# A change to a kernel

A Trainium2 kernel in Tile. Each change is traced through the code before it is run; then its result is given, and at the end why.

## The inputs

From the reference program:

~~~python
D_MODEL = 1024
BATCH = 1
SEQ = 512
DEPTH = 1
CHUNK = 64
Q_BLOCK = 128
EPS = 1e-6
D_FF = 2816
N_MOD = 9
GDN_HEADS = 4
GDN_DK = 128
GDN_DV = 128
CONV_K = 4
MLA_HEADS = 4
MLA_NOPE = 128
MLA_ROPE = 64
MLA_V = 128
MLA_Q_LORA = 384
MLA_KV_LORA = 256
ROPE_BASE = 10000.0
GDN_WIDTH = GDN_HEADS * GDN_DV
MLA_WIDTH = MLA_HEADS * MLA_V
MIX_WIDTH = GDN_WIDTH + MLA_WIDTH
IN_SPLITS = (GDN_HEADS * GDN_DK,
             GDN_HEADS * GDN_DK,
             GDN_WIDTH,
             GDN_WIDTH,
             GDN_HEADS,
             GDN_HEADS,
             MLA_Q_LORA,
             MLA_KV_LORA,
             MLA_ROPE)
N_IN = sum(IN_SPLITS)
IN_OFFSETS = tuple(int(o) for o in np.cumsum(IN_SPLITS)[:-1])
kernel_name = "hybrid_gdn_mla_macaron_adaln_block"
~~~

The reference program's inputs, by name, type and shape:

~~~text
x: float32 [1, 512, 1024]
c: float32 [1, 1024]
positions: int32 [1, 512]
w_ada: float32 [1, 1024, 9216]
b_ada: float32 [1, 9216]
ffn1_w_in: float32 [1, 1024, 5632]
ffn1_w_out: float32 [1, 2816, 1024]
w_in: float32 [1, 1024, 2760]
gdn_conv_w: float32 [1, 4, 1536]
gdn_a_log: float32 [1, 4]
gdn_dt_bias: float32 [1, 4]
gdn_norm_w: float32 [1, 128]
mla_q_norm_w: float32 [1, 384]
mla_w_uq: float32 [1, 384, 768]
mla_kv_norm_w: float32 [1, 256]
mla_w_ukv: float32 [1, 256, 1024]
qkn_q_nope: float32 [1, 128]
qkn_q_rope: float32 [1, 64]
qkn_k_nope: float32 [1, 128]
qkn_k_rope: float32 [1, 64]
mla_out_norm_w: float32 [1, 128]
w_out: float32 [1, 1024, 1024]
ffn2_w_in: float32 [1, 1024, 5632]
ffn2_w_out: float32 [1, 2816, 1024]
~~~

## The kernel

This version passes the check below. Parts that the changes do not touch are left out, as marked.

~~~python
import math
from contextlib import contextmanager
import numpy as np
import concourse.bass as bass
import concourse.tile as tile
from concourse import mybir
from concourse.masks import make_identity
from concourse._compat import with_exitstack
F32 = mybir.dt.float32
F32R = mybir.dt.float32r
I32 = mybir.dt.int32
AF = mybir.ActivationFunctionType
# ... lines 13 to 26 left out
def drain(*gens):
    gens = list(gens)
    while gens:
# ... lines 30 to 32 left out
class Side:
    def __init__(self, wide=1):
        self.todo, self.open, self.wide, self.at = [], [], wide, 0
    def add(self, *gens):
        self.todo.extend(gens)
    def step(self, n=1):
        for _ in range(n):
            while len(self.open) < self.wide and self.todo:
                self.open.append(self.todo.pop(0))
            if not self.open:
                return
            self.at %= len(self.open)
            if next(self.open[self.at], "end") == "end":
                self.open.pop(self.at)
            else:
                self.at += 1
    def flush(self):
        while self.open or self.todo:
            self.step()
class Rates:
    def __init__(self, sides, rates):
        self.sides, self.rates, self.at = sides, rates, 0
    def step(self, n=1):
        self.at += n
        for side, r in zip(self.sides, self.rates):
            side.step(int(self.at * r + .01) - int((self.at - n) * r + .01))
class Block:
# ... lines 60 to 90 left out
    def traced(self):
# ... lines 92 to 94 left out
        found += every[next(k for k in reversed(range(len(every))) if every[k] is last) + 1:]
# ... lines 96 to 108 left out
    def matmuls_in_order(self, after=None):
        self.loose = set()
        with self.traced() as block:
            yield
        for i in block:
            if i.engine == mybir.EngineType.PE and i.name not in self.loose:
                if after:
                    self.follow(i, after)
                after = i.name
        self.last_mm = after
# ... lines 119 to 131 left out
    def rsqrt(self, v, n, y=None, t=None):
        nc = self.nc
        y = self.small(n, "ry", bufs=6) if y is None else y
# ... lines 135 to 137 left out
        t = self.small(n, "rt") if t is None else t
# ... lines 139 to 199 left out
    def prefetch(self, n):
        while len(self.ready) < n and self.specs:
# ... lines 202 to 514 left out
    def ffn1(self):
# ... lines 516 to 525 left out
        def units(f0, f1):
            for f in range(f0, f1):
                ps = []
                for _ in range(2):
# ... lines 530 to 532 left out
                    side.step()
                    ps.append(p)
                side.step(1)
                consts.step()
# ... lines 537 to 545 left out
    def down(self, act, gate, norm):
# ... lines 547 to 566 left out
        for t in range(last):
            if t == 1:
                self.masks()
            for i, _ in enumerate(parts(t, full)):
                side.step((2, 1, 2)[i])
# ... lines 572 to 712 left out
    def ffn2_rest(self, ps):
# ... lines 714 to 722 left out
        tasks, fill = {}, {}
# ... lines 724 to 734 left out
        def down(k0, m, start, rate):
# ... lines 736 to 763 left out
            for t in range(KT):
                for k in range(m):
                    fill.setdefault(at(t * m + k), []).append(lambda t=t, k=k: k_step(t, k))
# ... lines 767 to 845 left out
        for s in range(0, stop + 13):
# ... lines 847 to 850 left out
            for go in fill.pop(s, []):
# ... lines 852 to 854 left out
        assert not fill
# ... lines 856 to 951 left out
    def masks(self):
# ... lines 953 to 958 left out
        g.affine_select(out=self.emask, in_=self.emask, pattern=[[1, P]], compare_op=ALU.is_ge, fill=-200.0, base=0,
                        channel_multiplier=-1)
        self.triu = next(room)
        g.affine_select(out=self.triu, in_=self.ones, pattern=[[1, P]], compare_op=ALU.is_ge, fill=0.0, base=0,
# ... lines 963 to 965 left out
        g.affine_select(out=dv, in_=self.ones.rearrange("p (j i) -> p j i", i=16), pattern=[[-16, 8], [0, 16]],
                        compare_op=ALU.is_ge, fill=0.0, base=0, channel_multiplier=1)
        g.affine_select(out=dv, in_=dv, pattern=[[16, 8], [0, 16]], compare_op=ALU.is_ge, fill=0.0, base=15,
# ... lines 969 to 971 left out
        g.affine_select(out=mv, in_=self.ones.rearrange("p (j i) -> p j i", i=16), pattern=[[-16, 8], [0, 16]],
                        compare_op=ALU.is_ge, fill=0.0, base=-16, channel_multiplier=1)
        g.affine_select(out=mv, in_=mv, pattern=[[16, 8], [0, 16]], compare_op=ALU.is_ge, fill=0.0, base=31,
# ... lines 975 to 981 left out
    def sincos(self, ang):
        nc, v = self.nc, self.nc.vector
        two_pi = 2.0 * math.pi
        cs, rest = [], two_pi
        for bits in (9, 20, 32, 44):
            c = math.floor(rest * 2.0 ** bits) / 2.0 ** bits
            cs.append(c)
            rest -= c
# ... lines 990 to 1034 left out
    def dense_units(self, n, side, steps, finish, tied=False):
        if tied:
            self.prefetch(2)
        for i in range(n):
            u, p = self.ready.pop(0) if tied else self.next_unit(), self.acc()
            for k in range(0, 8, 2):
                self.dense(p, u, self.h, k0=k, k1=k + 2)
                side.step(steps)
# ... lines 1043 to 1049 left out
    def latents(self, nb):
# ... lines 1051 to 1056 left out
        def gather(ps):
            parts, acc = [], None
            for p in ps:
# ... lines 1060 to 1062 left out
                if acc is None:
# ... lines 1064 to 1231 left out
    def squares(self, ft, keep=None):
        nc = self.nc
        ss = self.const([P, 16], s="l2")
        for p in range(NB):
# ... lines 1236 to 1238 left out
            if keep is not None:
# ... lines 1240 to 1325 left out
    def inverse(self, p):
# ... lines 1327 to 1339 left out
        py = self.aux()
# ... lines 1341 to 1352 left out
        py, y = self.aux(), self.slot(s="Y")
# ... lines 1354 to 1376 left out
        py, y = self.aux(), self.slot(s="Y")
# ... lines 1378 to 1389 left out
        self.inv[p] = un
    def solve(self, p, vT):
# ... lines 1392 to 1395 left out
        u = self.inv[p]
# ... lines 1397 to 1403 left out
            self.kd[p] = self.slot(s="kd")
            self.mul(h4(self.kd[p]), h4(kt), self.bc(self.kcd[:, c4], 4), nc.gpsimd)
        yield
        pu = self.aux()
        for h in range(4):
            nc.tensor.matmul(pu[:, hs(h)], u[:, hs(h)], vb[:, hs(h)], start=True, stop=True)
        self.us[p] = self.slot(s="uu")
        nc.scalar.copy(self.us[p], pu)
        yield
        if p == 0:
            self.wk[p] = True
            return
        pw = self.aux()
        for h in range(4):
            nc.tensor.matmul(pw[:, hs(h)], kbg[:, hs(h)], u[:, hs(h)], start=True, stop=True)
        self.wk[p] = self.slot(s="w")
        nc.scalar.copy(self.wk[p], pw)
    def recur(self, p):
        nc = self.nc
        h4 = lambda x: x.rearrange("p (h d) -> p h d", h=4)
        hs = lambda h: slice(h * P, (h + 1) * P)
        S, last = self.S, p == NB - 1
        ts = slice(p * P, (p + 1) * P)
        o = self.slot(s="o")
        if S is None:
            vn = self.us[p]
        else:
            pw = self.aux()
            for h in range(4):
                nc.tensor.matmul(pw[:, hs(h)], self.wk[p][:, hs(h)], S[:, hs(h)], start=True, stop=True)
            vn = self.slot(s="vn")
            nc.vector.tensor_tensor(out=vn, in0=self.us[p], in1=pw, op=ALU.subtract)
            if not last:
                sg = self.slot(s="Sg")
                self.mul(h4(sg), h4(S), self.bc(self.gl[:, 4 * p:4 * p + 4], 4), nc.gpsimd)
            pq = self.aux()
            for h in range(4):
                nc.tensor.matmul(pq[:, hs(h)], self.qT[h][:, ts], S[:, hs(h)], start=True, stop=True)
            for h in range(4):
                nc.scalar.activation(o[:, hs(h)], pq[:, hs(h)], AF.Copy, scale=self.eG[:, 4 * p + h:4 * p + h + 1])
        yield
        if not last:
            pst = self.aux()
            for h in range(4):
                nc.tensor.matmul(pst[:, hs(h)], self.kd[p][:, hs(h)], vn[:, hs(h)], start=True, stop=True)
            self.S = self.slot(s="S")
            if S is None:
                nc.vector.tensor_copy(self.S, pst)
            else:
                nc.vector.tensor_tensor(out=self.S, in0=sg, in1=pst, op=ALU.add)
        po = self.aux()
        for h in range(4):
            nc.tensor.matmul(po[:, hs(h)], self.qk[p][:, hs(h)], vn[:, hs(h)], start=True, stop=True)
        if S is None:
            nc.scalar.copy(o, po)
        else:
            nc.vector.tensor_tensor(out=o, in0=o, in1=po, op=ALU.add)
        self.o[p] = o
        yield
    def gated_out(self, p):
        nc = self.nc
        ss = self.small(4, "gs")
        self.head_squares(self.o[p], ss)
        ve = self.small(4, "ve")
        nc.vector.scalar_tensor_tensor(out=ve, in0=ss, scalar=1.0 / P, in1=self.oe[:, 4 * p:4 * p + 4], op0=ALU.mult,
                                       op1=ALU.add)
        r = self.rsqrt(ve, 4)
        yield
        on = self.head_scale(self.o[p], r)
        yield
        j = self.vcol["gdn_norm_w"]
        pt = self.aux()
        for h in range(4):
            nc.tensor.transpose(pt[:, h * P:(h + 1) * P], on[:, h * P:(h + 1) * P], self.ident)
        m = self.slot(s="mf")
        ts = slice(p * P, (p + 1) * P)
        for h in range(4):
            hs = slice(h * P, (h + 1) * P)
            mh, ml = self.mixed[h]
            nc.vector.scalar_tensor_tensor(out=m[:, hs], in0=pt[:, hs], scalar=self.cwT[:, j:j + 1],
                                           in1=self.zT[h][:, ts], op0=ALU.mult, op1=ALU.mult)
            nc.scalar.copy(mh[:, ts], m[:, hs])
            nc.vector.tensor_tensor(out=ml[:, ts], in0=m[:, hs], in1=mh[:, ts].bitcast(F32), op=ALU.subtract)
        yield
    def head_squares(self, o, ss):
        sq = self.slot(s="hn")
        self.nc.scalar.activation(sq, o, AF.Square)
        self.nc.vector.tensor_reduce(out=ss, in_=sq.rearrange("p (h d) -> p h d", h=4), axis=AX.X, op=ALU.add)
    def head_scale(self, o, r):
        on = self.slot(s="on")
        h4 = lambda x: x.rearrange("p (h d) -> p h d", h=4)
        self.mul(h4(on), h4(o), self.bc(r, 4))
        return on
    def head_tiles(self, tiles, gain):
        pt = self.aux()
        for b in range(NB):
            self.nc.tensor.transpose(pt[:, b * P:(b + 1) * P], tiles[b], self.ident)
        t = self.slot(s="nT")
        self.nc.scalar.activation(t, pt, AF.Copy, scale=gain)
        return t
    def prep_q(self, q):
        nc = self.nc
        room = self.slot(s="sq3")
        s3, ve = room[:, :48], room[:, 48:80]
        for b in range(NB):
            for g in range(2):
                c = 6 * (2 * b + g)
                s = self.slot(s="aqq")
                nc.scalar.activation(s[:, :384], q[b][g][:, :384], AF.Square)
                nc.vector.tensor_reduce(out=s3[:, c:c + 6], in_=s[:, :384].rearrange("p (e d) -> p e d", e=6), axis=AX.X,
                                        op=ALU.add)
            if b % 2:
                yield
        s3 = s3.rearrange("p (q e) -> p q e", e=3)
        nc.vector.tensor_tensor(out=ve[:, :16], in0=s3[:, :, 0], in1=s3[:, :, 1], op=ALU.add)
        nc.vector.tensor_scalar(out=ve[:, :16], in0=ve[:, :16], scalar1=1.0 / 128, scalar2=EPS, op0=ALU.mult, op1=ALU.add)
        nc.vector.tensor_scalar(out=ve[:, 16:], in0=s3[:, :, 2], scalar1=1.0 / 64, scalar2=EPS, op0=ALU.mult, op1=ALU.add)
        r = self.rsqrt(ve, 32, room[:, 80:112], room[:, 112:144])
        rqn, rqr = r[:, :16], r[:, 16:]
        qr = []
        for b in range(0, NB, 2):
            x = self.slot(s="qrx").rearrange("p (b h c) -> p b h c", b=2, h=4)
            for e in range(2):
                for g in range(2):
                    qv = q[b + e][g][:, :384].rearrange("p (h d) -> p h d", h=2)[:, :, 128:]
                    c = 4 * (b + e) + 2 * g
                    self.mul(x[:, e, 2 * g:2 * g + 2, :], qv, self.bc(rqr[:, c:c + 2], 2, 64))
            o = self.slot(s="qro")
            tb = lambda t: t[:, b:b + 2, :].unsqueeze(2).to_broadcast([P, 2, 4, 64])
            self.rope(o.rearrange("p (b h c) -> p b h c", b=2, h=4), x, tb(self.rope_c["q"]), tb(self.rope_s["q"]))
            qr += [o[:, :256], o[:, 256:]]
            yield
        for g in range(2):
            pt = self.aux()
            for b in range(NB):
                nc.tensor.transpose(pt[:, b * P:(b + 1) * P], qr[b][:, g * P:(g + 1) * P], self.ident)
            t = self.slot(s="qrT")
            nc.scalar.copy(t, pt)
            self.qrT.append(t)
        for b in range(NB):
            for g in range(2):
                for e in range(2):
                    qv, c = q[b][g][:, 192 * e:192 * e + P], 4 * b + 2 * g + e
                    nc.scalar.activation(qv, qv, AF.Copy, scale=rqn[:, c:c + 1])
        yield
        for h in range(4):
            c = (h % 2) * 192
            self.qnT.append(self.head_tiles([q[b][h // 2][:, c:c + P] for b in range(NB)], self.gqn))
            yield
    def prep_k(self, kn):
        nc = self.nc
        sk_n = self.const([P, 16], s="skn")
        kr = self.kab[:, :288].rearrange("p (b c) -> p b c", b=NB)[:, :, :64]
        s = self.slot(s="krq")
        sv = s[:, :256].rearrange("p (b c) -> p b c", b=NB)
        nc.scalar.activation(sv, kr, AF.Square)
        ss = self.small(4, "krs")
        nc.vector.tensor_reduce(out=ss, in_=sv, axis=AX.X, op=ALU.add)
        rr = self.rms_cols(ss, 4, 64)
        kx = self.slot(s="krx")
        xv = kx[:, :256].rearrange("p (b c) -> p b c", b=NB)
        self.mul(xv, kr, self.bc(rr, 4, 64))
        ko = self.slot(s="kro")
        ov = ko.rearrange("p (b e c) -> p b e c", b=NB, e=2)
        self.rope(ov[:, :, 0, :], xv, self.rope_c["k"], self.rope_s["k"])
        nc.vector.tensor_copy(ov[:, :, 1, :], ov[:, :, 0, :])
# ... lines 1570 to 1601 left out
    def attend(self, i, g, v):
# ... lines 1603 to 1607 left out
        for p, h in zip(ps, heads):
            if self.ao[h] is None:
                self.ao[h] = self.slot(s="ao")
                self.al[h] = self.const([P, NB], s="al")
            nc.tensor.matmul(p[:, :n], self.qnT[h][:, ts], self.knT[h][:, :n], start=True, stop=False)
        for e, p in enumerate(ps):
            rp = slice(64 * e, 64 * e + 64)
            nc.tensor.matmul(p[:, :n], self.qrT[g][rp, ts], self.krT[rp, :n], start=False, stop=True,
                             tile_position=(64 * e, 0))
        pr = []
        for p, h in zip(ps, heads):
            nc.vector.memset(p[0:64, n - 64:n], -1.0e30)
            m = self.small(1, "mx")
            nc.vector.tensor_reduce(out=m, in_=p[:, :n], axis=AX.X, op=ALU.max, negate=True)
            pr.append(self.slot(s="pr"))
            self.table(pr[-1][:, :n], p[:, :n], AF.Exp, bias=m, accum_out=self.al[h][:, i:i + 1])
        yield
        both = 2 * n <= NT
        pT = []
        for e in range(2):
            if e == 0 or not both:
                pt = self.aux()
            at = e * n if both else 0
            for b in range(i + 1):
                nc.tensor.transpose(pt[:, at + b * P:at + (b + 1) * P], pr[e][:, b * P:(b + 1) * P], self.ident)
            if both and e == 0:
                continue
            t = self.slot(s="pT")
            nc.scalar.copy(t[:, :at + n], pt[:, :at + n])
            pT += [t[:, :n], t[:, n:]] if both else [t]
            yield
        po = self.aux()
        for e, h in enumerate(heads):
            for b in range(i + 1):
                nc.tensor.matmul(po[:, e * P:(e + 1) * P], pT[e][:, b * P:(b + 1) * P], v[b][:, h * P:(h + 1) * P],
                                 start=(b == 0), stop=(b == i))
            nc.scalar.copy(self.ao[h][:, ts], po[:, e * P:(e + 1) * P])
            yield
        self.left[g] -= 1
        if self.left[g] == 0:
            for h in heads:
                yield from self.attended(h)
                yield
    def attended(self, h):
        nc = self.nc
        ss, ve = self.small(4, "as"), self.small(4, "ve")
        nc.vector.scalar_tensor_tensor(out=ve, in0=self.al[h], scalar=EPS, in1=self.al[h], op0=ALU.mult, op1=ALU.mult)
        self.head_squares(self.ao[h], ss)
        nc.vector.scalar_tensor_tensor(out=ve, in0=ss, scalar=1.0 / P, in1=ve, op0=ALU.mult, op1=ALU.add)
        r = self.rsqrt(ve, 4)
        yield
        on = self.head_scale(self.ao[h], r)
        pt = self.aux()
        for i in range(NB):
            nc.tensor.transpose(pt[:, i * P:(i + 1) * P], on[:, i * P:(i + 1) * P], self.ident)
        yield
        j = self.vcol["mla_out_norm_w"]
        gain = self.cwT[:, j:j + 1]
        mh, ml = self.mixed[4 + h] = self.slot(F32R, "mh"), self.slot(F32R, "ml")
        nc.scalar.activation(mh, pt, AF.Copy, scale=gain)
        nc.vector.scalar_tensor_tensor(out=ml, in0=pt, scalar=gain, in1=mh.bitcast(F32), op0=ALU.mult, op1=ALU.subtract)
    def mixer(self, nb):
        nc, tc = self.nc, self.tc
        lat = self.latents(nb)
        self.dp = self.ctx.enter_context(tc.tile_pool(name="dp", bufs=1, space=bass.MemoryType.DRAM))
        sides = chain, deltas, att = Side(), Side(), Side()
        self.q = self.kv = None
        chain.add(self.lifts(*lat))
        self.ao, self.al, self.left, self.mixed = [None] * 4, [None] * 4, [NB] * 2, [None] * 8
        self.zT, kT, qT, vT = [], [], [], []
        def z_done(i, p):
            z = self.slot(s="z")
            done = nc.scalar.copy(z, p).ins
            self.zT.append(z)
            return done
        def conv_done(ct0, dst):
            def f(i, p):
                dst.append(self.conv(p, ct0 + i))
            return f
        def silu(tiles):
            for t in tiles:
                self.table(t, t, AF.Silu)
        self.inv = [None] * NB
        self.kd, self.us, self.o, self.wk = ([None] * NB for _ in range(4))
        self.S = None
        def prepared():
            self.qrT, self.qnT, self.knT = [], [], []
            while self.q is None:
                yield
            yield from self.prep_q(self.q)
            while self.kv is None:
                yield
            k, v = self.kv
            yield from self.prep_k(k)
            att.wide = 2
            att.add(*(self.attend(i, g, v) for g in range(2) for i in range(NB)))
        att.add(prepared())
        self.dense_units(4, Rates(sides, (1, 0, 0.25)), 1, conv_done(4, kT))
        chain.flush()
        silu(kT)
        def bases():
            yield from self.base_blocks()
            inv = Side(wide=4)
            inv.add(*(self.inverse(p) for p in range(NB)))
            while inv.open or inv.todo:
                inv.step()
                yield
        chain.add(self.delta_k(kT), self.delta_a(kT), bases())
        self.dense_units(4, Rates(sides, (0.75, 0, 1.5)), 1, conv_done(0, qT))
        silu(qT)
        deltas.add(self.delta_qk(kT, qT), self.delta_q(qT))
        self.dense_units(4, Rates(sides, (0.75, 0.5, 1)), 1, conv_done(8, vT))
        silu(vT)
        def solving():
            solves = Side(wide=2)
            solves.add(*(self.solve(p, vT) for p in range(NB)))
            while solves.open or solves.todo:
                solves.step(2)
                yield
        chain.add(solving())
        self.dense_units(4, Rates(sides, (1, 0.75, 2)), 1, z_done, True)
        silu(self.zT)
        accum = self.slot(s="na")
        fill = Side()
        def others():
            while att.open or att.todo:
                att.step()
                yield
# ... lines 1736 to 1751 stand in the diff
            gated = Side(wide=NB)
            for p in range(NB):
                while self.wk[p] is None:
                    loosely(chain, 1)
                for _ in self.recur(p):
                    loosely(chain, 2)
                    loosely(rest, 4)
                    if not rest.open and not rest.todo:
                        fill.step(3)
                    gated.step(2)
                gated.add(self.gated_out(p))
                gated.step()
                if p == 1:
                    def half():
                        while len(gated.todo) + len(gated.open) > 2:
                            yield
                        yield from self.out_half(0, accum)
                    fill.add(half())
            while rest.open or rest.todo:
                loosely(rest, 1)
            fill.step(4)
            gated.flush()
            fill.flush()
            self.new_h()
            self.tm = [self.slot(s="tm") for _ in range(KT)]
            drain(self.out_half(1, accum, na))
            drain(na)
        return self.norm_half(1, accum, 6, True)
    def out_attended(self):
        nc = self.nc
        for t in range(KT):
            if t % 2 == 0:
                u = self.next_unit(ahead=1)
            p = self.acc()
            for k in range(4):
                self.dense(p, u[t % 2], self.mixed[4:], k0=k, k1=k + 1, last=3)
                if k < 3:
                    yield
            nc.vector.scalar_tensor_tensor(out=self.xT[t], in0=p, scalar=self.mod[5][:, t:t + 1], in1=self.xT[t],
                                           op0=ALU.mult, op1=ALU.add)
            yield
    def out_half(self, half, accum, na=None):
        nc = self.nc
        ts = slice(half * HALF, half * HALF + HALF)
        if half == 0:
            self.wide = []
        for t in range(KT):
            if half == 0 and t % 2 == 0:
                self.wide.append(self.next_unit(ahead=1 if t < 6 else 0))
            if half == 1 and t > 0 and t % 2 == 0:
                self.prefetch(t // 2)
            p = self.acc()
            self.dense(p, self.wide[t // 2][t % 2], self.mixed, ts, k1=4, last=3)
            yield
            nc.vector.scalar_tensor_tensor(out=self.xT[t][:, ts], in0=p[:, ts], scalar=self.mod[5][:, t:t + 1],
                                           in1=self.xT[t][:, ts], op0=ALU.mult, op1=ALU.add)
            self.square_in(t, ts, accum)
            if na and t in (1, 2, 5):
                next(na, None)
@with_exitstack
def tile_block(ctx, tc, ins, out):
    k = Block(ctx, tc, ins, out)
    k.plan_units()
    k.setup()
    act = k.ffn1()
    nb = k.down(act, k.mod[2], 3)
    nb = k.mixer(nb)
    k.late_exit()
    k.ffn2(nb)
_INS = ['x', 'c', 'positions', 'w_ada', 'b_ada', 'ffn1_w_in', 'ffn1_w_out', 'w_in', 'gdn_conv_w', 'gdn_a_log',
        'gdn_dt_bias', 'gdn_norm_w', 'mla_q_norm_w', 'mla_w_uq', 'mla_kv_norm_w', 'mla_w_ukv', 'qkn_q_nope',
        'qkn_q_rope', 'qkn_k_nope', 'qkn_k_rope', 'mla_out_norm_w', 'w_out', 'ffn2_w_in', 'ffn2_w_out']
def kernel(**inputs):
    import numpy as _np
    import concourse.bacc as _bacc
    from concourse.bass_utils import run_bass_kernel_spmd as _run
    nc = _bacc.Bacc("TRN2", target_bir_lowering=False, num_devices=1)
    arrays, ins = {}, {}
    for name in _INS:
        a = _np.ascontiguousarray(inputs[name])
        arrays[f"in_{name}"] = a
        ins[name] = nc.dram_tensor(f"in_{name}", a.shape, mybir.dt.from_np(a.dtype), kind="ExternalInput").ap()
    out = nc.dram_tensor("out_x", (1, NT, D), F32, kind="ExternalOutput").ap()
    with tile.TileContext(nc) as tc:
        tile_block(tc, ins, out)
    r = _run(nc, [arrays], core_ids=[0])
    return r.results[0]["out_x"]
~~~

## The check

Each version is built for the chip and then run in the instruction-level simulator with its race detector on. The run must end, and the outputs must be finite and agree with the reference within bounds. A version can fail by a data race, a semaphore race, a deadlock, NaN or inf, wrong values, a read of memory that it has not written, or a refusal by the build. The simulator fills memory that was never written with NaN and refuses most reads of bytes that still belong to an earlier tile. Tile gives a tile its slot at its first write; tiles of one tag take their slots in the order in which the code first writes them, while other ready work may be reordered; a deadlock over slots is found when the kernel is built.

## Change 1, to the kernel above

~~~diff
--- before.py
+++ after.py
@@ -1736,16 +1736,19 @@
             fill.add(self.out_attended())
         rest = Side(wide=3)
         rest.add(others())
-        while self.wk[1] is None or deltas.open or deltas.todo:
-            chain.step(2)
-            deltas.step()
-            rest.step(4)
-            if not rest.open and not rest.todo:
-                fill.step(1)
         def loosely(side, n):
             with self.traced() as block:
                 side.step(n)
             self.loose.update(i.name for i in block)
+        with self.matmuls_in_order():
+            turn = 0
+            while self.wk[1] is None or deltas.open or deltas.todo:
+                chain.step(1)
+                loosely(deltas, 1)
+                loosely(rest, 4)
+                turn += 1
+                if not rest.open and not rest.todo and (self.inv[-1] is None or turn % 2):
+                    fill.step(1)
         na = self.norm_half(0, accum, 6, True)
         self.mixed[:4] = [(self.slot(F32R, "mh"), self.slot(F32R, "ml")) for _ in range(4)]
         with self.matmuls_in_order():
~~~

### Trace

1. The diff has one hunk, in `mixer`.
- The loop `while self.wk[1] is None or deltas.open or deltas.todo` moves below `loosely` and inside a new `with self.matmuls_in_order():`.
- `chain.step(2)` becomes `chain.step(1)`.
- `deltas.step()` and `rest.step(4)` become `loosely(deltas, 1)` and `loosely(rest, 4)`; these add names to `self.loose`.
- `fill.step(1)` gains the condition `self.inv[-1] is None or turn % 2`.
- No new tile, tag, shape or engine appears. What moves is the trace order of `chain`, `deltas`, `rest` and `fill`, the order of `slot()`, `aux()`, `acc()` and `small()` calls, and the ordering edges among TensorE instructions.

2. New names. `loosely` is now defined before the loop that calls it. It runs `self.loose.update(...)`, and `matmuls_in_order` opens with `self.loose = set()`, so the set exists on the first trip. `turn = 0` precedes `turn += 1`. `self.inv = [None] * NB` is set earlier in `mixer`; with 512 tokens and blocks of 128, NB is 4 and `self.inv[-1]` is `self.inv[3]`, set by `self.inv[p] = un` at the end of `inverse(3)`. Every name is bound before use.

3. Nesting of `traced()`. `loosely` opens `self.traced()` inside the `self.traced()` of `matmuls_in_order`. The printed line collects the instructions after a marker: `found += every[next(k ... if every[k] is last) + 1:]`. An inner block that traces nothing yields an empty slice, and the outer block slices from its own marker. A step on an empty `deltas` returns at `if not self.open: return`, so `loosely(deltas, 1)` then adds no names. The rest of `traced` is left out.

4. Do the new edges form a cycle? After the block, the loop walks `block` in trace order and calls `self.follow(i, after)`, then `after = i.name`. Each edge points from a later-traced TensorE instruction to an earlier-traced one. Data dependencies also point backward in trace order. The first call has `after=None`, so the first matmul gets no edge. The second `matmuls_in_order()` resets `self.loose` and starts again from `None`. Edges and data dependencies alone cannot close a cycle.

5. Does the loop end? `self.wk[1]` is set at the end of `solve(1)` by `self.wk[p] = self.slot(s="w")`, driven by `solving()` in `chain`. `chain` has `wide=1`, so `bases()` finishes all four `inverse` generators before `solving()` starts. Each trip advances `chain` by one step, and `solving()` runs `solves.step(2)` per step. Trip 1 makes one chain step and up to four `rest` steps; a middle trip is the same; the last trip is the one in which `wk[1]` is set or `deltas` empties. For the same chain work the loop takes up to twice as many trips, and it ends.

6. Does the slower chain let a reader be traced before its writer? `solve` reads `u = self.inv[p]` after `bases()` in the same serial side, so rate does not matter. `recur(p)` reads `self.us[p]`, `self.kd[p]`, `self.wk[p]`, guarded by `while self.wk[p] is None: loosely(chain, 1)`. For p = 0, `self.wk[p] = True` follows the write of `self.us[0]`. `self.qk[p]` and `self.qT` come from `deltas`, empty at loop exit. `deltas` now gets one step per chain step instead of one per two. The bodies of `delta_qk` and `delta_q` are left out. `delta_k` and `delta_a` stand first in `chain`, and `chain` received about 12 + 12 + 16 = 40 steps in the three `dense_units` calls (16 side steps each, rates 0.75, 0.75, 1) before this loop, while `deltas` received 8 + 12 = 20.

7. `fill` now runs further ahead of `chain`. `out_attended` reads `self.mixed[4:]` and updates `self.xT[t]`. It is stepped only under `not rest.open and not rest.todo`, and `others()` ends only when `att` is empty, after `attended(h)` has set `self.mixed[4 + h]` for all four heads. `out_attended` has 8 tiles of 4 yields, 32 steps. If it finishes earlier, `half()` is still added only at `p == 1`, behind it in the `wide=1` side, so the two updates of `xT[t]` keep their trace order. `self.next_unit(ahead=1)` is still taken first by `out_attended`, four times, then by `out_half(0)`.

8. PSUM accumulation under the new interleave. The Trainium skill, "PSUM — Partial Sum Buffer", states that a starting matmul clears the written-bits of its whole bank in the quadrants it writes. `out_attended` holds a group open over yields: `k0=k, k1=k + 1, last=3` for k = 0..3 on `p = self.acc()`. Between those steps the chain issues `start=True` matmuls on `pu` or `pw` from `self.aux()`, which are other live tiles and so other banks. In `solve`, four matmuls into one bank each have `start=True, stop=True` on disjoint columns and none accumulates. In `attend`, the group over `b` for one head is traced between two yields, and head e = 0 closes before e = 1 starts. No group loses its bits.

9. Lifetime of `aux()` tiles across yields. `attend` holds `pt` over no foreign allocation before its copy, but holds `po` over the yield between heads, and `attended` holds `pt` over one yield. With `att.wide = 2` that is at most two or three tiles held. The chain now makes one step instead of two between `rest` calls. In the other direction, chain tiles now see up to four `rest` steps after every chain step. `solve` reads `pu` and `pw` by `nc.scalar.copy` before its yield, so it holds none. The yields of `inverse` around `py` are left out, as are `aux`, `acc` and `slot`.

10. Can edges and slots deadlock together? A cycle needs an ordered matmul waiting for a slot whose release waits on a later ordered matmul. The ordered set is `chain` plus `fill`. `acc()` tiles in `out_attended` are written by four matmul steps and read by `scalar_tensor_tensor` before the next `self.acc()`, so one is live at a time. The ordered `aux()` tiles `pu` and `pw` in `solve` are released by a ScalarE copy that depends only on earlier instructions. Slots of one tag are first written in code order, which is the direction of the edges. A holder such as `po` in `attend` needs only `pT` and `v[b]`, which come from earlier steps, not from this loop's chain steps. The printed lines give no cycle; the buffer counts and the SBUF total cannot be formed, and live SBUF tiles overlap differently only by `rest` finishing sooner relative to `chain`.

11. Weighing. No fault is certain on the printed lines. The arithmetic is unchanged, all semaphores are generated from tile dependencies, and the new edges follow trace order. The riskiest new access is the earlier `fill.step(1)` reading `self.mixed[4:]` with an open accumulation group; it is closed by `if not rest.open and not rest.todo` and by its separate `acc()` tile. The remaining risk is a slot deadlock at build from the new interleave in unprinted pools. The forecast is a pass.

Verdict before the run: it passes the check (chance of passing: 85 in 100).

### Result

The version read memory that it had not written, or went out of bounds.

~~~text
RuntimeError: Attempt to read data for sbuf tensor mh1173_5844 (id: 938) accessed memory that's potentially conflicting with
  - hh587_3157 (line 78, id: 511)
  - T1135_5670 (line 78, id: 918)
~~~

## Trying a fix

The message says `mh1173_5844` was read where its bytes still lie under `hh587_3157` and `T1135_5670`: part of it was unwritten. `half()` starts `out_half(0)`, which reads columns 0 to 255 of `self.mixed[:4]`, once at most two `gated` generators remain. That count fits only after four were added. After p = 1, `gated_out(0)` has ended and `gated_out(1)` has made one of the three steps to its writes, so the count is already 1. Behind a pending `out_attended` the test came late enough. Now `chain.step(1)` gives more trips, and `fill.step(1)` likely finishes `out_attended` earlier, so `fill.step(3)` at p = 2 reads columns 128 to 255 before their write. Step 7 kept only the `xT` order. The repair needs a wait on blocks 0 and 1 themselves, marked after their writes; changing rates would leave the premise.

~~~diff
--- before.py
+++ after.py
@@ -1485,4 +1485,5 @@
             nc.scalar.copy(mh[:, ts], m[:, hs])
             nc.vector.tensor_tensor(out=ml[:, ts], in0=m[:, hs], in1=mh[:, ts].bitcast(F32), op=ALU.subtract)
+        self.gated[p] = True
         yield
     def head_squares(self, o, ss):
@@ -1689,5 +1690,5 @@
                 self.table(t, t, AF.Silu)
         self.inv = [None] * NB
-        self.kd, self.us, self.o, self.wk = ([None] * NB for _ in range(4))
+        self.kd, self.us, self.o, self.wk, self.gated = ([None] * NB for _ in range(5))
         self.S = None
         def prepared():
@@ -1767,5 +1768,5 @@
                 if p == 1:
                     def half():
-                        while len(gated.todo) + len(gated.open) > 2:
+                        while self.gated[0] is None or self.gated[1] is None:
                             yield
                         yield from self.out_half(0, accum)
~~~

All four heads of blocks 0 and 1 are now written in trace order before `out_half(0)` reads them. The wait ends, because `gated.flush()` comes before `fill.flush()`. No tile or instruction is added. `out_half(0)` can still start during p = 2, so its `acc()` tiles and weight units may overlap `recur` differently from the passing kernel. A slot deadlock in the left-out pools is the remaining risk, and it is modest. Chance of passing: 85 in 100.

The patched version passed the check.

The run confirms that waiting for `gated_out(0)` and `gated_out(1)` removes the early read; the patched version was not run on a chip. The patch cures the fault and gives up only a start of `out_half(0)` before those writes. "Step 7 kept only the `xT` order" is false: it also kept the `next_unit` order and the `self.mixed[4:]` guard. "Columns 0 to 255" rests on `HALF`, which is not printed. When `out_attended` ends remains a guess.

## Why change 1 failed

Tile takes dependencies from trace order: a read waits for the writes traced before it, and a write traced after it comes too late. Before the change `out_attended` most likely still held the `wide=1` side. It leaves on its 33rd step, and with `rest` empty `recur(0)` and `recur(1)` supply 12, so 19 or more in the first loop expose the guard; the trip count is not printed. On a chip the same order would multiply stale bytes into `xT` (not run).

The trace in hindsight. Step 7 stopped short. It saw that `out_attended` may end earlier, then answered with "`half()` is still added only at `p == 1`, behind it in the `wide=1` side, so the two updates of `xT[t]` keep their trace order". That sentence holds for `xT`, but the step never asked whether `half()` waits for the writes of `self.mixed[:4]`.

Step 7's "32 steps" is 32 yields; a 33rd step removes the generator. Step 5 found up to twice the trips and never turned that into `fill` steps. Step 6 asked whether a reader can be traced before its writer, but looked at `solve` and `recur` and left out `out_half(0)`.

Step 11's "all semaphores are generated from tile dependencies" does not cover a read traced before its write. It named the wrong access as the riskiest: `self.mixed[4:]` was guarded, while `self.mixed[:4]` had only a count that was already met, and the forecast of a pass was false. Step 10's "only by `rest` finishing sooner relative to `chain`" is false too: `fill` also moves ahead of `chain`, as step 7 had found.

To carry over. When a change alters the step rates of interleaved generators, follow each side that can now finish earlier to the generator queued behind it. Evaluate that generator's guard with real counts, and confirm that every slice it reads has already been written in trace order.
